# A change to a kernel

A Trainium2 kernel in raw Bass. Each change is traced through the code before it is run; then its result is given, and at the end why.

## The inputs

From the reference program:

~~~python
D_MODEL = 1024
BATCH = 1
SEQ = 1024
DEPTH = 1
DEC_BATCH = 8
DEC_SEQ = 8
PAST_LEN = 2048
PAGE_SIZE = 128
HEAD_DIM = 64
A_WIDTH = D_MODEL // 2
N_HEADS_A = A_WIDTH // HEAD_DIM
IDX_HEADS = 4
IDX_DIM = 64
IDX_SCALE = (IDX_HEADS * IDX_DIM) ** -0.5
ATT_SCALE = HEAD_DIM ** -0.5
TOPK_MAX = 256
Q_BLOCK = 128
REL_BUCKETS = 32
REL_MAX_DIST = 128
HEAD_B = 64
B_WIDTH = D_MODEL // 2
N_HEADS_B = B_WIDTH // HEAD_B
D_DECAY = 64
D_AAA = 64
D_GATE = 128
GN_EPS = 64e-5
D_FF = 4 * D_MODEL
RMS_EPS = 1e-6
RWKV_SPLIT = (B_WIDTH, D_DECAY, B_WIDTH, B_WIDTH, D_AAA, D_GATE)
RWKV_COLS = 3 * B_WIDTH + D_DECAY + D_AAA + D_GATE
RWKV_OFF = 3 * A_WIDTH + IDX_HEADS * IDX_DIM + IDX_DIM + IDX_HEADS
SPLIT_SIZES = (A_WIDTH, A_WIDTH, A_WIDTH, IDX_HEADS * IDX_DIM, IDX_DIM, IDX_HEADS, RWKV_COLS, D_MODEL, D_MODEL)
N_COLS = RWKV_OFF + RWKV_COLS + 2 * D_MODEL
kernel_name = 'hybrid_dsa_rwkv7_gated_step'
~~~

The reference program's inputs, by name, type and shape:

~~~text
x_prompt: float32 [1, 1024, 1024]
x_sample: float32 [8, 8, 1024]
cache_k: float32 [160, 128, 8, 64]
cache_v: float32 [160, 128, 8, 64]
cache_idx_k: float32 [160, 128, 64]
state_wkv: float32 [8, 8, 64, 64]
state_shift: float32 [8, 1024]
page_table: int32 [8, 16]
rel_bias: float32 [32, 8]
norm_mix: float32 [1024]
w_in: float32 [1024, 5700]
rwkv_mu: float32 [1792]
rwkv_w0: float32 [512]
rwkv_w2: float32 [64, 512]
rwkv_a0: float32 [512]
rwkv_a2: float32 [64, 512]
rwkv_g2: float32 [128, 512]
rwkv_k_k: float32 [512]
rwkv_k_a: float32 [512]
rwkv_r_k: float32 [8, 64]
rwkv_ln_w: float32 [512]
rwkv_ln_b: float32 [512]
w_branch_a: float32 [512, 1024]
w_branch_b: float32 [512, 1024]
w_out: float32 [1024, 1024]
norm_mlp: float32 [1024]
w_mlp_in: float32 [1024, 4096]
w_mlp_out: float32 [4096, 1024]
norm_final: float32 [1024]
~~~

## The kernel

This version passes the check below. Parts that the changes do not touch are left out, as marked.

~~~python
import itertools
from contextlib import ExitStack
import concourse.bass as bass
import numpy as np
from concourse import mybir
F32 = mybir.dt.float32
BF16 = mybir.dt.bfloat16
I32 = mybir.dt.int32
ALU = mybir.AluOpType
ACT = mybir.ActivationFunctionType
AX = mybir.AxisListType
ds = bass.ds
D = 1024
KO = D // 128
# ... lines 15 to 17 left out
NT = TP + TS
# ... lines 19 to 22 left out
HP = HA // 2
IH = 4
TOPK = 256
FF = 4 * D
# ... lines 27 to 32 left out
CH = [(0, 384), (384, 384), (768, 320)]
CHX = [(0, 384), (384, 384), (768, 328)]
class Prog:
    def __init__(self, nc, stack):
        self.nc, self.stack = nc, stack
        self.used = set()
# ... lines 39 to 43 left out
    def sb(self, name, shape, dt=F32, stack=None):
        return (stack or self.stack).enter_context(self.nc.sbuf_tensor(self._name(name), shape, dt))
    def ps(self, name, shape, stack):
        return stack.enter_context(self.nc.psum_tensor(self._name(name), shape, F32))
    def sem(self, name):
        self.sems.append(self.counts.enter_context(self.nc.semaphore(self._name(name))))
        return self.sems[-1]
    def stage(self, program, *args, **kw):
        self.sems = []
        with ExitStack() as self.counts:
            program(self.nc, self, *args, **kw)
            with self.nc.Block() as block:
                @block.sync
                def _(sp):
                    for s in self.sems:
                        sp.sem_clear(s)
    def dram(self, name, shape, dt=F32):
        return self.nc.dram_tensor(name, shape, dt, kind="Internal").ap()
class Chain:
    def __init__(self, eng, sem):
        self.eng, self.sem, self.n, self.seen = eng, sem, 0, 0
    def mark(self, ins):
        self.n += 1
        ins.then_inc(self.sem, 1)
# ... lines 68 to 71 left out
    def done(self, ins):
        self.mark(ins)
        self.wait()
# ... lines 75 to 80 left out
    p.ones = p.sb("ones", [128, 128])
# ... lines 82 to 101 left out
    own = ExitStack()
    xn = p.sb("x_rows", [128, 2, D], stack=own)
    ps = p.ps("xT_ps", [128, 2, 2, 512], own)
    x_in = [p.sem(f"x_in{b}") for b in range(2)]
    turned, kept = p.sem("x_turned"), p.sem("xT_kept")
    moved = [p.sem("x_moved_by_act"), p.sem("x_moved_by_dve")]
    xt_d = p.xt_d.rearrange("k p t -> p k t")
# ... lines 109 to 113 left out
            def load(n, b):
                sp.dma_start(xn[:, b, :], xp[ds(n * 128, 128), :]).then_inc(x_in[b], 16)
# ... lines 116 to 147 left out
        def evacuate(eng, copy, half):
            def one(n, b, rows):
                eng.wait_ge(turned, n + 1)
                src = ps[:, b, half, :].rearrange("p (k t) -> p k t", k=4)[:, :, 0:rows]
                copy(p.hT[:, half * 4:half * 4 + 4, ds(n * 128, rows)], src).then_inc(moved[half], 1)
            with eng.Fori(0, 4) as i:
                for b in range(2):
                    one(i * 2 + b, b, 128)
            one(8, 0, TS + NB)
        @block.scalar
        def _(act):
            evacuate(act, nc.scalar.copy, 0)
        @block.vector
        def _(dve):
            evacuate(dve, nc.vector.tensor_copy, 1)
def norm_t(nc, p, x, gain, out=None):
    own = ExitStack()
    out = x if out is None else out
    sq = p.sb("squares", [128, 4, 384], stack=own)
    rs = p.sb("rstd", [128, 3, 384], stack=own)
    ps = p.ps("sumsq_ps", [128, 3, 512], own)
    g = p.sb("gain", [128, KO], stack=own)
    eps = p.sb("eps", [128, 1], stack=own)
    g_in, squared, summed, rooted, chain = (p.sem(n) for n in ("gain_in", "squared", "summed", "rooted", "norm_chain"))
    with own, nc.Block() as block:
        @block.sync
        def _(sp):
            with nc.allow_non_contiguous_dma(reason="one gain per channel"):
                sp.dma_start(g[:, :], gain.rearrange("(k p) -> p k", p=128)).then_inc(g_in, 16)
        @block.gpsimd
        def _(pool):
            nc.gpsimd.memset(eps[:, :], 1e-6).then_inc(g_in, 1)
# ... lines 180 to 194 left out
        def _(pe):
            n = 0
            for c, (t0, w) in enumerate(CH):
                for k in range(KO):
                    pe.wait_ge(squared, n + 1)
                    nc.tensor.matmul(ps[:, c, 0:w], p.ones[:, :], sq[:, n % 4, 0:w], start=(k == 0),
                                     stop=(k == KO - 1)).then_inc(summed, 1)
                    n += 1
# ... lines 203 to 215 left out
    SLOTS = 4
    def __init__(self, nc, p, own, tag, chunks):
        self.nc, self.p, self.chunks = nc, p, chunks
        self.w = p.sb(f"w_{tag}", [128, self.SLOTS, KO * 128], stack=own)
        self.ps = p.ps(f"ps_{tag}", [128, 2, 3, 512], own)
        self.w_in = [p.sem(f"w_in_{tag}{s}") for s in range(self.SLOTS)]
        self.made = p.sem(f"made_{tag}")
        self.taken = [p.sem(f"taken_{tag}{s}") for s in range(2)]
    @staticmethod
    def nth(n, of=1, more=0):
        if isinstance(n, int):
            return n // of + more
        i, per, c = n
        return i * (per // of) + (c // of + more)
# ... lines 230 to 238 left out
        for c0, src in parts:
# ... lines 240 to 242 left out
    def multiply(self, pe, n, rhs, width=128, slices=KO, extra=0, last_slice=None):
# ... lines 244 to 249 left out
        for c, (t0, m) in enumerate(self.chunks):
# ... lines 251 to 256 left out
    def evacuate(self, eng, n, one):
        eng.wait_ge(self.made, self.nth(n, 1, 1))
        s = self.place(n) % 2
        for c, (t0, m) in enumerate(self.chunks):
            ins = one(c, self.ps[:, s, c, 0:m], slice(t0, t0 + m))
            if c == len(self.chunks) - 1:
                ins.then_inc(self.taken[s], 1)
class Keeper:
    def __init__(self, nc, p, own, tag, dense):
        self.nc, self.p, self.d = nc, p, dense
        self.stage = p.sb(f"stage_{tag}", [128, 2, NTX], stack=own)
        self.copied = p.sem(f"copied_{tag}")
        self.stored = [p.sem(f"stored_{tag}{b}") for b in range(2)]
    def keep(self, act, n, block, rows=128):
# ... lines 271 to 274 left out
        for c, (t0, m) in enumerate(d.chunks):
# ... lines 276 to 282 left out
    own = ExitStack()
# ... lines 284 to 287 left out
        def _(sp):
            for n in range(2):
                d.load(sp, n, (0, w_in[:, W_QI + n * 128:W_QI + n * 128 + 128]))
            d.load(sp, 2, (0, w_in[:, W_KI:W_KI + 68]))
        @block.tensor
        def _(pe):
            for n in range(3):
                d.multiply(pe, n, p.hT, 128 if n < 2 else 68)
        @block.scalar
        def _(act):
            for n in range(3):
                keeper.keep(act, n, B_QI + n, 128 if n < 2 else 68)
            act.wait_ge(keeper.stored[0], 32)
            act.wait_ge(keeper.stored[1], 16)
# ... lines 302 to 327 left out
    own = ExitStack()
# ... lines 329 to 335 left out
    dotted, relued, added, turned, rows_made, chain, stored = (
        p.sem(n) for n in ("dotted", "relued", "added", "kw_turned_s", "kw_rows", "score_chain", "idxk_stored"))
# ... lines 338 to 341 left out
        def _(sp):
            sp.dma_start(qi[:, :, :], p.proj[B_QI:B_QI + 2, :, 0:NT].rearrange("b p t -> p b t")).then_inc(ins_q, 16)
            for e in range(2):
                sp.dma_start(ki[64 * e:64 * e + 64, :], p.proj[B_KI, 0:64, 0:NT]).then_inc(ins_k, 16)
            sp.dma_start(kw[:, :], p.proj[B_KI, 0:68, 0:NT]).then_inc(ins_w, 16)
            sp.wait_ge(rows_made, 3)
            sp.dma_start(idxk_prompt.rearrange("b (i q) d -> q (b i) d", q=128), kn[:, 0:NI, 0:64]).then_inc(stored, 16)
            sp.dma_start(idxk_sample.rearrange("b t d -> (b t) d"), kn[0:TS, NI, 0:64]).then_inc(stored, 16)
            sp.wait_ge(stored, 32)
# ... lines 351 to 375 left out
        def _(act):
            for u, (i, h) in enumerate(units):
                act.wait_ge(dotted, u + 1)
                if u >= 4:
                    act.wait_ge(added, u - 3)
                m, n = (128, (i + 1) * 128) if i < NI else (TS, TS)
                nc.scalar.activation(rel[0:m, u % 4, 0:n], dots[0:m, u % 3, 0:n], ACT.Relu).then_inc(relued, 1)
# ... lines 383 to 415 left out
    own = ExitStack()
    pt = p.sb("page_ids", [1, NB * NPG], I32, stack=own)
    pages = p.sb("idx_pages", [128, 2, NPG * 64], stack=own)
    kt = p.sb("idx_keys_T", [128, 2, TP], stack=own)
# ... lines 420 to 427 left out
    page_in = [[p.sem(f"idx_page_in{b}_{by}") for by in ("sp", "act")] for b in range(2)]
    turned, kt_made, staged, dotted, weighed, summed, backed, kept, chain = (p.sem(n) for n in (
        "pages_turned", "kt_made", "qw_staged", "past_dotted", "past_weighed", "past_summed", "scores_backed",
        "scores_kept", "past_chain"))
    def load(eng, odd, b, s):
        for g in range(odd, NPG, 2):
            page = eng.value_load(pt[0:1, ds(b * NPG + g, 1)], min_val=0, max_val=cache_idx_k.shape[0] - 1)
            eng.dma_start(pages[:, s, g * 64:g * 64 + 64], cache_idx_k[ds(page, 1), :, :].rearrange("a p d -> (a p) d"))\
                .then_inc(page_in[s][odd], 16)
# ... lines 437 to 546 left out
    own = ExitStack()
# ... lines 548 to 563 left out
    bias = p.ps("bias_ps", [128, 2, 512], own)
    nb_in, nb_wide, nb_made, nb_sub, nb_kept = (p.sem("nb_" + n) for n in ("in", "wide", "made", "sub", "kept"))
    h_kept = p.sem("h_kept")
    chain, s_mask, m_kept = (p.sem(n) for n in ("select_chain", "sample_masked", "mask_kept"))
# ... lines 568 to 713 left out
def rwkv(nc, p, a, wkv_prompt, wkv_sample, const_d):
    own = ExitStack()
    w_in = a["w_in"]
    def sb(name, shape, dt=F32):
        return p.sb(name, shape, dt, stack=own)
    _, at = rwkv_constants()
# ... lines 720 to 722 left out
    low = sb("lora_in", [128, NTX])
    gd = sb("gate_in", [128, NTX])
    mul = sb("mu_lora", [128, 2])
# ... lines 726 to 735 left out
    mm = sb("chunk_middle", [128, NC])
# ... lines 737 to 739 left out
    kt, bt = dif[1], dif[0]
# ... lines 741 to 745 left out
    rows = sb("k_b_v_rows", [128, 4, 3, 128])
# ... lines 747 to 767 left out
    PB, XB, LO, HI = (4, 6), (5, 7), 2, 5
# ... lines 769 to 782 left out
    S = {n: p.sem("rw_" + n) for n in (*ROUND, "once_in", "lora_act", "lora_dve", "pool", "dve", "h_in", "gate_made",
                                       "gate_kept")}
    gate_w = [p.sem(f"rw_gate_w{b}") for b in range(2)]
    gate_out = [p.sem(f"rw_gate_out{b}") for b in range(2)]
    HS = [slice(64 * h, 64 * h + 64) for h in range(2)]
    Q = [slice(32 * q, 32 * q + 32) for q in range(4)]
# ... lines 789 to 795 left out
    with own, nc.Block() as block:
# ... lines 797 to 1174 left out
        def _(act):
# ... lines 1176 to 1271 left out
            for i in range(HP):
# ... lines 1273 to 1313 left out
                for c_, (t0, w) in enumerate(CH):
                    act.wait_ge(S["gn_var"], i * 3 + (3 if c_ == 0 else c_ + 1))
                    nc.scalar.activation(nrm[:, t0:t0 + w], B[:, LO + c_, 0:w], ACT.Sqrt, bias=eps_gn[:, 0:1],
                                         scale=1.0 / 64).then_inc(S["gn_root"], 1)
# ... lines 1318 to 1322 left out
        def _(dve):
# ... lines 1324 to 1389 left out
            def keep_x(i, L, l):
# ... lines 1391 to 1398 left out
                elif l < LV - 1:
                    to = xx[:, L, :, :, :].rearrange("p a n c -> p (a n) c")
# ... lines 1401 to 1550 left out
BUCKETS, MAX_DIST = 32, 128
NE, NW = 383, 384
SCALE = DH ** -0.5
def bucket_one_hot():
# ... lines 1555 to 1558 left out
    one = (np.arange(BUCKETS)[:, None] == b[None, :]).astype(np.float32)
    return np.ascontiguousarray(one[:, ::-1])
def weave(*streams):
    ahead = [[next(s), n, s] for n, s in enumerate(streams)]
    while ahead:
        first = min(ahead)
# ... lines 1565 to 1571 left out
def attention(nc, p, k_prompt, v_prompt, k_sample, v_sample, cache_k, cache_v, page_table):
    own = ExitStack()
    def sb(name, shape, dt=F32):
        return p.sb(name, shape, dt, stack=own)
# ... lines 1576 to 1599 left out
    T = p.ps("turn_ps", [128, 512], own)
# ... lines 1601 to 1604 left out
    OS, BK = M[:, 0:128], M[:, 128:256]
# ... lines 1606 to 1616 left out
    S = {n: p.sem("at_" + n) for n in names}
    k_in = [p.sem(f"at_k_in{j}") for j in range(2)]
    v_in = [p.sem(f"at_v_in{j}") for j in range(NQ)]
    HS = [slice(64 * h, 64 * h + 64) for h in range(2)]
# ... lines 1621 to 1628 left out
    with own, nc.Block() as block:
# ... lines 1630 to 1707 left out
        def _(pe):
# ... lines 1709 to 1713 left out
            def logits(G, n):
# ... lines 1715 to 1719 left out
                Q = i * NCH + P_BEFORE[t] + n
# ... lines 1721 to 1822 left out
            def sample_values(b, q_):
# ... lines 1824 to 1831 left out
                for g in range(q_ * QP, min(q_ * QP + QP, NPG + 1)):
                    for c in range(HP):
                        right = vp[:, g, c * 128:c * 128 + 128] if g < NPG else vn[:, c * 128:c * 128 + 128]
# ... lines 1835 to 1873 left out
        def _(act):
# ... lines 1875 to 1882 left out
            def keep_turned(i, key):
                n = i * NTURN + number[key]
                act.wait_ge(S["turned"], n + 1)
                if key[0] in "vk":
                    a = min(4, NI + 1 - 4 * key[1])
                    w = 128 if key[1] < 2 else TS
                    rows = vr if key[0] == "v" else kr
# ... lines 1890 to 1892 left out
                    dst, src = rows[0:w, 4 * key[1]:4 * key[1] + a, :], T[0:w, 0:a * 128]
                    src = src.rearrange("p (a c) -> p a c", a=a)
                else:
# ... lines 1896 to 1901 left out
                    dst, src = pt[:, m % 8, 0:w], T[:, 0:w]
# ... lines 1903 to 1932 left out
            def keep_keys():
                for J in range(NB * NQ):
                    b, j = divmod(J, NQ)
                    for c in (1, 3):
# ... lines 1937 to 1940 left out
                        nc.scalar.copy(ktb[:, J % 2, c, :], KT[:, 1, :]).then_inc(S["kt_act"], 1)
            def probs():
# ... lines 1943 to 1945 left out
                nc.scalar.copy(vn[0:TS, :], X[0:TS, :]).then_inc(S["vn_made"], 1)
# ... lines 1947 to 1960 left out
        def _(dve):
# ... lines 1962 to 1971 left out
            def keep_chunk(G, n, h):
# ... lines 1973 to 1975 left out
                Q = i * NCH + P_BEFORE[t] + n
# ... lines 1977 to 1996 left out
                last = mx[:, h, 0:1]
                if len(cut) == 3:
                    ch.done(V.tensor_scalar(mx[:, h, 3:4], mx[:, h, 1:2], mx[:, h, 2:3], None, ALU.max))
                    last = mx[:, h, 3:4]
                elif len(cut) == 2:
                    last = mx[:, h, 1:2]
                V.tensor_scalar(ng[:, s:s + 1], mx[:, h, 0:1], last, -1.0, ALU.max, ALU.mult).then_inc(S["kept"], 1)
# ... lines 2004 to 2008 left out
            def out(G):
                i, t = divmod(G, NI)
                dve.wait_ge(S["out_made"], G + 1)
                ch.done(V.tensor_copy(rb[:, :], O[:, 128:256]))
                V.tensor_tensor(p.att_t[:, i, t * 128:t * 128 + 128], O[:, 0:128], rb[:, :], ALU.mult)\
                    .then_inc(S["out_kept"], 1)
# ... lines 2015 to 2035 left out
            def keep_keys():
                for J in range(NB * NQ):
                    b, j = divmod(J, NQ)
                    for c in (0, 2):
                        yield b + 0.2 * j + 0.05 * c + 0.001
                        dve.wait_ge(S["k_turned"], J * HP + c + 1)
# ... lines 2042 to 2044 left out
            def mask(b, j):
# ... lines 2046 to 2048 left out
                if j == 0:
                    dve.wait_ge(S["mk_in"], (b + 1) * 16 * HP)
# ... lines 2051 to 2057 left out
                V.tensor_tensor_reduce(out=ls[:, s, j * W:j * W + W], in0=X[:, :], in1=mk[:, j * W:j * W + W],
                                       scale=1.0, scalar=NEG, op0=ALU.add, op1=ALU.max, accum_out=mxs[:, s, j:j + 1])\
# ... lines 2060 to 2079 left out
            def attend():
                for b in range(NB):
# ... lines 2082 to 2098 left out
                    V.tensor_scalar(ar[:, :], OS, ris[:, s:s + 1], None, ALU.mult).then_inc(S["rows"], 1)
                    yield b + 1.46
                    dve.wait_ge(S["back"], b + 1)
                    for h in range(2):
                        src = BK[HS[h], :].rearrange("p (c r) -> p c r", c=HP)[:, :, h * ST:h * ST + ST]
                        V.tensor_copy(p.att_t[HS[h], :, TP + b * ST:TP + b * ST + ST], src).then_inc(S["done"], 1)
            weave(prompt(), keep_keys(), sample(), attend())
            dve.wait_ge(S["done"], 2 * NB)
            dve.wait_ge(S["out_kept"], NI * HP)
def shift_rows(nc, p, shift_prompt, shift_sample):
    own = ExitStack()
    rows = p.sb("last_rows", [1 + NB, D], stack=own)
    ps = p.ps("last_rows_ps", [1 + NB, 2, 512], own)
    turned, kept, out = (p.sem("sh_" + n) for n in ("turned", "kept", "out"))
    with own, nc.Block() as block:
        @block.tensor
        def _(pe):
            for k in range(KO):
                ins = nc.tensor.transpose(ps[:, k // 4, (k % 4) * 128:(k % 4) * 128 + 128],
                                          p.hT[:, k, TP - 1:NT:ST], p.ident[:, :])
            ins.then_inc(turned, 1)
        @block.vector
        def _(dve):
            dve.wait_ge(turned, 1)
            nc.vector.tensor_copy(rows[:, :], ps[:, :, :].rearrange("p a c -> p (a c)")).then_inc(kept, 1)
        @block.sync
        def _(sp):
            sp.wait_ge(kept, 1)
# ... lines 2127 to 2244 stand in the diff
    gain_rows = p.sb("gain_of_columns", [128, D], stack=own)
    sq = p.sb("squares", [128, 2, D], stack=own)
    ss, rt, rv = (p.sb(n, [128, NI + 1], stack=own) for n in ("sum_of_squares", "root", "root_inverse"))
    eps = p.sb("eps", [128, 1], stack=own)
    ps = p.ps("y_ps", [128, 4, D], own)
    gain_in, eps_set, turned, squared, rooted, chain, kept = (
        p.sem("yo_" + n) for n in ("gain_in", "eps_set", "turned", "squared", "rooted", "chain", "kept"))
    out = [p.sem(f"yo_out{n}") for n in range(4)]
    yp = y_prompt.rearrange("b t d -> (b t) d")
    ys = y_sample.rearrange("b t d -> (b t) d")
    N = NI + 1
    W = [128] * NI + [TS]
    with own, nc.Block() as block:
        @block.gpsimd
        def _(pool):
            nc.gpsimd.memset(eps[:, :], 1e-6).then_inc(eps_set, 1)
        @block.tensor
        def _(pe):
            for n in range(N):
                if n >= 4:
                    pe.wait_ge(kept, n - 3)
                for k in range(KO):
                    ins = nc.tensor.transpose(ps[0:W[n], n % 4, k * 128:k * 128 + 128],
                                              x[:, k, n * 128:n * 128 + W[n]], p.ident[:, :])
                ins.then_inc(turned, 1)
        @block.scalar
        def _(act):
            def square(n):
                act.wait_ge(turned, n + 1)
                nc.scalar.activation(sq[0:W[n], n % 2, :], ps[0:W[n], n % 4, :], ACT.Square,
                                     accum_out=ss[0:W[n], n:n + 1]).then_inc(squared, 1)
            square(0)
            act.wait_ge(eps_set, 1)
            for n in range(N):
                if n + 1 < N:
                    square(n + 1)
                act.wait_ge(squared, n + 1)
                nc.scalar.activation(rt[0:W[n], n:n + 1], ss[0:W[n], n:n + 1], ACT.Sqrt, bias=eps[0:W[n], 0:1],
                                     scale=1.0 / D).then_inc(rooted, 1)
        @block.vector
        def _(dve):
            ch = Chain(dve, chain)
            dve.wait_ge(gain_in, 16)
            for n in range(N):
                dve.wait_ge(rooted, n + 1)
# ... lines 2290 to 2296 left out
        def _(sp):
            sp.dma_start(gain_rows[:, :], bass.AP(gain.tensor, 0, [[0, 128], [1, D]])).then_inc(gain_in, 16)
            for n in range(N):
                sp.wait_ge(kept, n + 1)
                dst = yp[n * 128:n * 128 + 128, :] if n < NI else ys
                sp.dma_start(dst, rows[0:W[n], n % 4, :]).then_inc(out[n % 4], 16)
            for s in range(4):
                sp.wait_ge(out[s], 16 * len(range(s, N, 4)))
def hybrid_step(nc, a, o, const_d, one_hot):
    stack = ExitStack()
    p = Prog(nc, stack)
    p.proj = p.dram("proj_T", (NBLK, 128, NTX))
    p.xt_d = p.dram("x_T", (KO, 128, NT))
    p.h_d = p.dram("h_T", (KO, 128, NT))
    p.bias_d = p.dram("bias_by_distance_d", (HA, 128, NW))
    p.rw_d = p.dram("rwkv_out_T", (HP, 128, NT))
    p.gate_d = p.dram("gates_T", (2 * KO, 128, NT))
    p.msk_d = p.dram("mask_of_sample", (NB, 2 * ST, NKS), BF16)
    with stack:
        p.stage(constants)
        p.mask = p.sb("mask", [128, M_OFF[-1]], BF16)
        with ExitStack() as first:
# ... lines 2319 to 2324 left out
            p.stage(causal_masks, first)
            p.stage(load_x, a["x_prompt"], a["x_sample"], a["state_shift"])
            p.stage(norm_t, p.hT, a["norm_mix"])
            p.stage(shift_rows, o["shift_prompt"], o["shift_sample"])
            p.stage(project_index, a["w_in"])
            p.stage(score_new, o["idxk_prompt"], o["idxk_sample"])
            p.stage(score_past, a["cache_idx_k"], a["page_table"])
            p.stage(project_and_select, a["w_in"], a["rel_bias"], one_hot)
        p.stage(rwkv, a, o["wkv_prompt"], o["wkv_sample"], const_d)
        p.att_t = p.sb("att_T", [128, HP, NT])
        with ExitStack() as seen:
            p.near = p.sb("near", [128, HA, 256], stack=seen)
            p.near_k = p.sb("near_of_sample", [128, 128 + ST], stack=seen)
# ... lines 2338 to 2348 stand in the diff
        "rwkv_k_a", "rwkv_r_k", "rwkv_ln_w", "rwkv_ln_b", "w_branch_a", "w_branch_b", "w_out", "norm_mlp",
        "w_mlp_in", "w_mlp_out", "norm_final"]
_OUTS = {"y_prompt": (1, TP, D), "y_sample": (NB, ST, D), "k_prompt": (1, TP, HA, DH), "v_prompt": (1, TP, HA, DH),
         "idxk_prompt": (1, TP, 64), "wkv_prompt": (1, 8, 64, 64), "shift_prompt": (1, D),
         "k_sample": (NB, ST, HA, DH), "v_sample": (NB, ST, HA, DH), "idxk_sample": (NB, ST, 64),
         "wkv_sample": (NB, 8, 64, 64), "shift_sample": (NB, D)}
def kernel(**inputs):
    import numpy as _np
    import concourse.bacc as _bacc
    from concourse import mybir as _mybir
    from concourse.bass_utils import run_bass_kernel_spmd as _run
    nc = _bacc.Bacc("TRN2", target_bir_lowering=False, num_devices=1)
    arrays, args = {}, {}
    for name in _INS:
        arr = _np.ascontiguousarray(inputs[name])
        arrays[f"in_{name}"] = arr
        args[name] = nc.dram_tensor(f"in_{name}", arr.shape, _mybir.dt.from_np(arr.dtype), kind="ExternalInput").ap()
# ... lines 2366 to 2373 left out
~~~

## The check

Each version is built for the chip and then run in the instruction-level simulator with its race detector on. The run must end, and the outputs must be finite and agree with the reference within bounds. A version can fail by a data race, a semaphore race, a deadlock, NaN or inf, wrong values, a read of memory that it has not written, or a refusal by the build. The simulator fills memory that was never written with NaN and refuses most reads of bytes that still belong to an earlier tile.

## Change 1, to the kernel above

~~~diff
--- before.py
+++ after.py
@@ -2127,118 +2127,336 @@
             sp.dma_start(shift_prompt, rows[0:1, :]).then_inc(out, 16)
             sp.dma_start(shift_sample, rows[1:1 + NB, :]).then_inc(out, 16)
             sp.wait_ge(out, 32)
-def merge_and_out(nc, p, x1, w_a, w_b, w_out):
+class Halves:
+    SLOTS, SUMS = 3, 2
+    STEPS = ("P1", "P2", "P5", "P6", "P3", "P7", "P4")
+    BANK = {"P1": 0, "P2": 1, "P5": 2, "P6": 0, "P3": 2, "P7": 0, "P4": 0}
+    OPENS = ("P1", "P2", "P5")
+    BY_ACT = ("P1", "P5", "P6", "P4")
+    BEFORE = {"P2": "P1", "P3": "P6", "P7": "P5"}
+    def __init__(self, nc, p, own, tag, kinds, kts):
+        self.nc, self.p, self.kinds, self.kts = nc, p, kinds, kts
+        self.w = p.sb(f"w_{tag}", [128, self.SLOTS, KO, 256], stack=own)
+        self.s = p.sb(f"w_sums_{tag}", [128, self.SUMS, 3, KO // 2, 128], stack=own)
+        self.ps = p.ps(f"ps_{tag}", [128, 2, 3, 512], own)
+        self.w_in = [p.sem(f"w_in_{tag}{s}") for s in range(self.SLOTS)]
+        self.made, self.by_act, self.by_dve = (p.sem(f"{n}_{tag}") for n in ("made", "kept_act", "kept_dve"))
+        self.summed = p.sem("summed_" + tag)
+        self.chain = p.sem("chain_" + tag)
+    def nth_made(self, u, step, c):
+        return 14 * u + 2 * self.STEPS.index(step) + c + 1
+    def nth_kept(self, u, step, c):
+        act = sum(8 for kind in self.kinds[:u] if kind == "keep")
+        dve = sum(6 if kind == "keep" else 14 for kind in self.kinds[:u])
+        keep = self.kinds[u] == "keep"
+        on_act = keep and step in self.BY_ACT
+        order = self.BY_ACT if on_act else [s for s in self.STEPS if not keep or s not in self.BY_ACT]
+        n = 2 * order.index(step) + c + 1
+        return (self.by_act, act + n) if on_act else (self.by_dve, dve + n)
+    def load(self, eng, u, src, m1, m2):
+        s = u % self.SLOTS
+        if u >= self.SLOTS:
+            eng.wait_ge(self.made, 14 * (u - self.SLOTS + 1))
+        k = src.shape[0] // 128
+        for n, m in enumerate((m1, m2)):
+            eng.dma_start(self.w[:, s, 0:k, 128 * n:128 * n + 128],
+                          src[:, m:m + 128].rearrange("(k p) c -> p k c", p=128)).then_inc(self.w_in[s], 16)
+    def sides(self, u):
+        s, kt = u % self.SLOTS, self.kts[u]
+        return (self.w[:, s, 0:kt, 0:128], self.w[:, s, kt:2 * kt, 0:128], self.w[:, s, 0:kt, 128:256],
+                self.w[:, s, kt:2 * kt, 128:256], *(self.s[:, u % self.SUMS, n, 0:kt, :] for n in range(3)))
+    def sum_weights(self, dve, ch, u):
+        V = self.nc.vector
+        a11, a12, a21, a22, s1, s2, s4 = self.sides(u)
+        dve.wait_ge(self.w_in[u % self.SLOTS], 32 * (u // self.SLOTS + 1))
+        ch.done(V.tensor_tensor(s1, a21, a22, ALU.add))
+        ch.mark(V.tensor_tensor(s2, s1, a11, ALU.subtract))
+        ch.done(V.tensor_tensor(a21, a11, a21, ALU.subtract))
+        V.tensor_tensor(s4, a12, s2, ALU.subtract).then_inc(self.summed, 1)
+    def multiply(self, pe, u, right, before=None):
+        a11, a12, s3, a22, s1, s2, s4 = self.sides(u)
+        left = {"P1": a11, "P2": a12, "P3": s4, "P4": a22, "P5": s1, "P6": s2, "P7": s3}
+        free = {"P1": (u - 1, "P4"), "P2": (u - 1, "P2"), "P5": (u - 1, "P3"), "P6": (u, "P1"), "P3": (u, "P5"),
+                "P7": (u, "P6"), "P4": (u, "P7")}
+        kt = self.kts[u]
+        pe.wait_ge(self.w_in[u % self.SLOTS], 32 * (u // self.SLOTS + 1))
+        for step in self.STEPS:
+            if step == "P5":
+                pe.wait_ge(self.summed, u + 1)
+            for c in range(2):
+                n, last = free[step]
+                if n >= 0:
+                    pe.wait_ge(*self.nth_kept(n, last, c))
+                for k in range(kt):
+                    if before and c == 0:
+                        before(step, k)
+                    ins = self.nc.tensor.matmul(self.ps[:, c, self.BANK[step], 0:272], left[step][:, k, :],
+                                                right[step][:, k, 272 * c:272 * c + 272],
+                                                start=(k == 0 and step in self.OPENS), stop=(k == kt - 1),
+                                                skip_group_check=True)
+                ins.then_inc(self.made, 1)
+    def out(self, eng, u, step, c):
+        eng.wait_ge(self.made, self.nth_made(u, step, c))
+        return self.ps[:, c, self.BANK[step], 0:272]
+    @staticmethod
+    def target(step, rows, c):
+        a = 272 * c
+        top, low = rows
+        return {"P1": top[:, a:a + 272], "P2": top[:, a:a + 272], "P6": top[:, 544 + a:816 + a],
+                "P3": top[:, 544 + a:816 + a], "P5": low[:, 544 + a:816 + a], "P7": low[:, 544 + a:816 + a],
+                "P4": low[:, a:a + 272]}[step]
+    def keep_by_act(self, act, u, rows):
+        for step in self.BY_ACT:
+            for c in range(2):
+                self.nc.scalar.copy(self.target(step, rows, c), self.out(act, u, step, c)).then_inc(self.by_act, 1)
+    def add_by_dve(self, dve, u, step, rows):
+        for c in range(2):
+            ps = self.out(dve, u, step, c)
+            if step in self.BEFORE:
+                dve.wait_ge(*self.nth_kept(u, self.BEFORE[step], c))
+            to = self.target(step, rows, c)
+            self.nc.vector.tensor_tensor(to, to, ps, ALU.add).then_inc(self.by_dve, 1)
+def right_sides(b, t1, t2, t4, kt):
+    b11, b21 = b[:, 0:kt, 0:544], b[:, kt:2 * kt, 0:544]
+    t3, b22 = b[:, 0:kt, 544:1088], b[:, kt:2 * kt, 544:1088]
+    return {"P1": b11, "P2": b21, "P3": b22, "P4": t4, "P5": t1, "P6": t2, "P7": t3}
+def merge_and_mlp(nc, p, x1, w_a, w_b, w_out, gain, w_1, w_2):
     own = ExitStack()
-    merged = p.sb("merged", [128, KO, NT], stack=own)
-    gate = p.sb("gates", [128, 4, NT], stack=own)
-    yb = p.sb("gated_b", [128, NT], stack=own)
-    rw_t = p.sb("rwkv_T", [128, HP, NT], stack=own)
-    d = Dense(nc, p, own, "mo", CH)
-    rw_in, x_in, merged_b = (p.sem("mo_" + n) for n in ("rw_in", "x_in", "b"))
-    gate_in = [p.sem(f"mo_gate_in{b}") for b in range(4)]
-    N = 2 * KO
+    H2, R, LO, HI = KO // 2, FF // D, slice(0, 544), slice(544, 1088)
+    A, BR, OUT, ML = 0, H2, 2 * H2, 3 * H2
+    N = ML + R * KO
+    d = Halves(nc, p, own, "mm", ["keep"] * (2 * H2) + ["add"] * H2 + (["keep"] * H2 + ["add"] * H2) * R,
+               [HP // 2] * (2 * H2) + [H2] * (H2 + R * KO))
+    merged = hid = p.sb("merged_then_hidden", [128, KO, NT], stack=own)
+    tm = p.sb("sums_of_right_sides", [128, 3, H2, 544], stack=own)
+    hm = p.sb("rwkv_T_and_gates_then_h_mlp", [128, KO, NT], stack=own)
+    rw_t, gate = hm[:, 0:HP, :], hm[:, HP:KO, :]
+    yb = p.sb("gated_b", [128, 2, NT], stack=own)
+    rs = p.sb("squares_then_rstd", [128, NT], stack=own)
+    g = p.sb("gain", [128, KO], stack=own)
+    eps = p.sb("eps", [128, 1], stack=own)
+    sq = p.ps("squares_ps", [128, 2, 512], own)
+    t1_x, t2_x = p.att_t[:, :, LO], p.att_t[:, :, HI]
+    t4_x = yb.rearrange("p a (b t) -> p (a b) t", b=2)
+    att_sums, rw_sums = tm[:, :, 0:HP // 2, :], tm[:, :, HP // 2:HP, :]
+    a_right = right_sides(p.att_t, att_sums[:, 0, :, :], att_sums[:, 1, :, :], att_sums[:, 2, :, :], HP // 2)
+    b_right = right_sides(rw_t, rw_sums[:, 0, :, :], rw_sums[:, 1, :, :], rw_sums[:, 2, :, :], HP // 2)
+    m_right = h_right = right_sides(merged, tm[:, 0, :, :], tm[:, 1, :, :], tm[:, 2, :, :], H2)
+    x_right = right_sides(hm, t1_x, t2_x, t4_x, H2)
+    rw_in, x_in, g_in, eps_set, a_sums, b_sums, a_gated, m_ready, hm_made, x_sums, squared, sq_added, summed, rooted, \
+        rstd, h_ready = (p.sem("mm_" + n) for n in (
+            "rw_in", "x_in", "g_in", "eps_set", "a_sums", "b_sums", "a_gated", "m_ready", "hm_made", "x_sums", "squared",
+            "sq_added", "summed", "rooted", "rstd", "h_ready"))
+    gate_in = [p.sem(f"mm_gate_in{n}") for n in range(2)]
     with own, nc.Block() as block:
         @block.sync
         def _(sp):
-            for n in range(3 * KO):
-                c = slice((n % KO) * 128, (n % KO) * 128 + 128)
-                d.load(sp, n, (0, (w_a, w_b, w_out)[n // KO][:, c]))
+            for u in range(2 * H2):
+                j = u % H2
+                d.load(sp, u, w_a if u < H2 else w_b, j * 128, (j + H2) * 128)
+                if u >= 2:
+                    if u - 2 < H2:
+                        sp.wait_ge(a_gated, u - 1)
+                    else:
+                        sp.wait_ge(m_ready, 2 * (u - 2 - H2) + 2)
+                for n in range(2):
+                    sp.dma_start(gate[:, 2 * (u % 2) + n, :], p.gate_d[KO * (u // H2) + j + H2 * n])\
+                        .then_inc(gate_in[u % 2], 16)
+                if u == 0:
+                    sp.dma_start(rw_t, p.rw_d.rearrange("c p t -> p c t")).then_inc(rw_in, 16)
+                if u == 2:
+                    sp.dma_start(x1[:, :, :], p.xt_d.rearrange("k p t -> p k t")).then_inc(x_in, 16)
+                    with nc.allow_non_contiguous_dma(reason="one gain per channel"):
+                        sp.dma_start(g[:, :], gain.rearrange("(k p) -> p k", p=128)).then_inc(g_in, 16)
+            for j in range(H2):
+                d.load(sp, OUT + j, w_out, j * 128, (j + H2) * 128)
+            for r in range(R):
+                for j in range(H2):
+                    d.load(sp, ML + r * KO + j, w_1, r * D + j * 128, r * D + (j + H2) * 128)
+                for j in range(H2):
+                    d.load(sp, ML + r * KO + H2 + j, w_2[r * D:r * D + D, :], j * 128, (j + H2) * 128)
+        @block.gpsimd
+        def _(pool):
+            nc.gpsimd.memset(eps[:, :], 1e-6).then_inc(eps_set, 1)
+            nc.gpsimd.memset(rs[:, :], 0.0).then_inc(eps_set, 1)
+        @block.tensor
+        def _(pe):
+            def wants(sem, n, step_, k_):
+                def before(step, k):
+                    if step == step_ and k == k_:
+                        pe.wait_ge(sem, n)
+                return before
+            def merged_ready(step, k):
+                if step in ("P1", "P2") and k == H2 - 1:
+                    pe.wait_ge(m_ready, 2 * H2 - (step == "P1"))
+            def norm_sums():
+                pe.wait_ge(sq_added, 4 * KO)
+                for c in range(4):
+                    if c >= 2:
+                        pe.wait_ge(rooted, c - 1)
+                    nc.tensor.matmul(sq[:, c % 2, 0:272], p.ones[:, :], rs[:, 272 * c:272 * c + 272], start=True,
+                                     stop=True).then_inc(summed, 1)
+            def x_ready(step, k):
+                if step in ("P1", "P2") and k == H2 - 1:
+                    pe.wait_ge(hm_made, 2 * H2 - (step == "P1"))
+                if step == "P5" and k == 0:
+                    pe.wait_ge(x_sums, H2)
+                if step == "P6" and k == 0:
+                    norm_sums()
+            for j in range(H2):
+                d.multiply(pe, A + j, a_right, wants(a_sums, 4, "P5", 0) if j == 0 else None)
+            pe.wait_ge(rw_in, 16)
+            for j in range(H2):
+                d.multiply(pe, BR + j, b_right, wants(b_sums, 4, "P5", 0) if j == 0 else None)
+            for j in range(H2):
+                d.multiply(pe, OUT + j, m_right, merged_ready if j == 0 else None)
+            for r in range(R):
+                def hidden_ready(step, k):
+                    if step in ("P1", "P2") and k == H2 - 1:
+                        pe.wait_ge(h_ready, 2 * H2 * (r + 1) - (step == "P1"))
+                for j in range(H2):
+                    d.multiply(pe, ML + r * KO + j, x_right, x_ready if r == 0 and j == 0 else None)
+                for j in range(H2):
+                    d.multiply(pe, ML + r * KO + H2 + j, h_right, hidden_ready if j == 0 else None)
         @block.scalar
         def _(act):
-            for n in range(N):
-                if n >= 4:
-                    act.wait_ge(d.taken[n % 2], (n - 4) // 2 + 1)
-                act.dma_start(gate[:, n % 4, :], p.gate_d[n]).then_inc(gate_in[n % 4], 16)
-                if n == 1:
-                    act.dma_start(rw_t[:, :, :], p.rw_d.rearrange("c p t -> p c t")).then_inc(rw_in, 16)
-            act.dma_start(x1[:, :, :], p.xt_d.rearrange("k p t -> p k t")).then_inc(x_in, 16)
-        @block.tensor
-        def _(pe):
-            for n in range(KO):
-                d.multiply(pe, n, p.att_t, slices=HP)
-            pe.wait_ge(rw_in, 16)
-            for n in range(KO, N):
-                d.multiply(pe, n, rw_t, slices=HP)
-            pe.wait_ge(merged_b, 3 * KO)
-            for n in range(N, N + KO):
-                d.multiply(pe, n, merged)
+            for j in range(H2):
+                d.keep_by_act(act, A + j, (merged[:, j, :], merged[:, j + H2, :]))
+            for j in range(H2):
+                if j:
+                    act.wait_ge(m_ready, 2 * j)
+                d.keep_by_act(act, BR + j, (yb[:, 0, :], yb[:, 1, :]))
+            act.wait_ge(g_in, 16)
+            def scaled(n):
+                nc.scalar.mul(hm[:, n, :], x1[:, n, :], g[:, n:n + 1]).then_inc(hm_made, 1)
+            n_sq = 0
+            for j in range(H2):
+                act.wait_ge(*d.nth_kept(OUT + j, "P3", 1))
+                scaled(j)
+                act.wait_ge(*d.nth_kept(OUT + j, "P4", 1))
+                scaled(j + H2)
+                for n in (j, j + H2):
+                    for c in range(4):
+                        if n_sq >= 2:
+                            act.wait_ge(sq_added, n_sq - 1)
+                        nc.scalar.activation(sq[:, c % 2, 0:272], x1[:, n, 272 * c:272 * c + 272], ACT.Square)\
+                            .then_inc(squared, 1)
+                        n_sq += 1
+            act.wait_ge(eps_set, 1)
+            for c in range(4):
+                act.wait_ge(summed, c + 1)
+                nc.scalar.activation(rs[:, 272 * c:272 * c + 272], sq[:, c % 2, 0:272], ACT.Sqrt, bias=eps[:, 0:1],
+                                     scale=1.0 / D).then_inc(rooted, 1)
+            for r in range(R):
+                for j in range(H2):
+                    d.keep_by_act(act, ML + r * KO + j, (hid[:, j, :], hid[:, j + H2, :]))
         @block.vector
         def _(dve):
             V = nc.vector
-            for n in range(N):
-                col, g = merged[:, n % KO, :], gate[:, n % 4, :]
-                dve.wait_ge(gate_in[n % 4], 16 * (n // 4) + 16)
-                if n < KO:
-                    d.evacuate(dve, n, lambda c, ps, t: V.tensor_tensor(col[:, t], ps, g[:, t], ALU.mult))
-                else:
-                    if n > KO:
-                        dve.wait_ge(merged_b, 3 * (n - KO))
-                    d.evacuate(dve, n, lambda c, ps, t: V.tensor_tensor(yb[:, t], ps, g[:, t], ALU.mult))
-                    dve.wait_ge(d.taken[n % 2], n // 2 + 1)
-                    for c, (t0, m) in enumerate(CH):
-                        V.tensor_tensor(col[:, t0:t0 + m], col[:, t0:t0 + m], yb[:, t0:t0 + m], ALU.add)\
-                            .then_inc(merged_b, 1)
+            ch = Chain(dve, d.chain)
+            def half_sums(b, sums, kt, sem):
+                b11, b12, b21, b22 = b[:, 0:kt, LO], b[:, 0:kt, HI], b[:, kt:2 * kt, LO], b[:, kt:2 * kt, HI]
+                t1, t2, t4 = (sums[:, n, :, :] for n in range(3))
+                V.tensor_tensor(t1, b12, b11, ALU.subtract).then_inc(sem, 1)
+                dve.wait_ge(sem, 1)
+                V.tensor_tensor(t2, b22, t1, ALU.subtract).then_inc(sem, 1)
+                V.tensor_tensor(b12, b22, b12, ALU.subtract).then_inc(sem, 1)
+                dve.wait_ge(sem, 2)
+                V.tensor_tensor(t4, b21, t2, ALU.subtract).then_inc(sem, 1)
+            def upper_sums(top, low, t1, t2):
+                ch.done(V.tensor_tensor(t1, top[:, HI], top[:, LO], ALU.subtract))
+                ch.mark(V.tensor_tensor(t2, low[:, HI], t1, ALU.subtract))
+                ch.done(V.tensor_tensor(top[:, HI], low[:, HI], top[:, HI], ALU.subtract))
+            d.sum_weights(dve, ch, 0)
+            half_sums(p.att_t, att_sums, HP // 2, a_sums)
+            for j in range(H2):
+                u, rows = A + j, (merged[:, j, :], merged[:, j + H2, :])
+                d.add_by_dve(dve, u, "P2", rows)
+                d.sum_weights(dve, ch, u + 1)
+                if j == 1:
+                    dve.wait_ge(rw_in, 16)
+                    half_sums(rw_t, rw_sums, HP // 2, b_sums)
+                for step in ("P3", "P7"):
+                    d.add_by_dve(dve, u, step, rows)
+                dve.wait_ge(gate_in[u % 2], 32 * (u // 2) + 32)
+                dve.wait_ge(*d.nth_kept(u, "P7", 1))
+                dve.wait_ge(*d.nth_kept(u, "P4", 1))
+                ch.mark(V.tensor_tensor(rows[0], rows[0], gate[:, 2 * (u % 2), :], ALU.mult))
+                V.tensor_tensor(rows[1], rows[1], gate[:, 2 * (u % 2) + 1, :], ALU.mult).then_inc(a_gated, 1)
+            dve.wait_ge(a_gated, H2)
+            for j in range(H2):
+                u, rows = BR + j, (yb[:, 0, :], yb[:, 1, :])
+                top, low, (gt, gl) = merged[:, j, :], merged[:, j + H2, :], (gate[:, 2 * (u % 2) + n, :] for n in range(2))
+                d.add_by_dve(dve, u, "P2", rows)
+                d.sum_weights(dve, ch, u + 1)
+                for step in ("P3", "P7"):
+                    d.add_by_dve(dve, u, step, rows)
+                dve.wait_ge(gate_in[u % 2], 32 * (u // 2) + 32)
+                dve.wait_ge(*d.nth_kept(u, "P7", 1))
+                ch.mark(V.tensor_tensor(rows[0], rows[0], gt, ALU.mult))
+                ch.done(V.tensor_tensor(rows[1][:, HI], rows[1][:, HI], gl[:, HI], ALU.mult))
+                V.tensor_tensor(top, top, rows[0], ALU.add).then_inc(m_ready, 1)
+                ch.mark(V.tensor_tensor(low[:, HI], low[:, HI], rows[1][:, HI], ALU.add))
+                dve.wait_ge(*d.nth_kept(u, "P4", 1))
+                ch.done(V.tensor_tensor(rows[1][:, LO], rows[1][:, LO], gl[:, LO], ALU.mult))
+                ch.mark(V.tensor_tensor(low[:, LO], low[:, LO], rows[1][:, LO], ALU.add))
+                dve.wait_ge(m_ready, 2 * j + 1)
+                upper_sums(top, low, tm[:, 0, j, :], tm[:, 1, j, :])
+                V.tensor_tensor(tm[:, 2, j, :], low[:, LO], tm[:, 1, j, :], ALU.subtract).then_inc(m_ready, 1)
             dve.wait_ge(x_in, 16)
-            for n in range(N, N + KO):
-                col = x1[:, n - N, :]
-                d.evacuate(dve, n, lambda c, ps, t: V.tensor_tensor(col[:, t], col[:, t], ps, ALU.add))
-            for s in range(2):
-                dve.wait_ge(d.taken[s], N // 2 + KO // 2)
-def mlp(nc, p, x1, hm, w_1, w_2):
-    own = ExitStack()
-    hid = p.sb("hidden", [128, KO, NT], stack=own)
-    d = Dense(nc, p, own, "ml", CH)
-    squared = p.sem("ml_squared")
-    R, PER = FF // D, 2 * KO
-    with own, nc.Block() as block:
-        @block.sync
-        def _(sp):
-            def load(i, n):
-                first = isinstance(i, int)
-                for j in range(KO):
-                    d.load(sp, n(j), (0, w_1[:, j * 128:j * 128 + 128] if first else w_1[:, ds(i * D + j * 128, 128)]))
-                for j in range(KO):
-                    c = slice(j * 128, j * 128 + 128)
-                    d.load(sp, n(KO + j), (0, w_2[0:D, c] if first else w_2[ds(i * D, D), c]))
-            load(0, lambda j: j)
-            with sp.Fori(1, R) as i:
-                load(i, lambda j: (i, PER, j))
-        @block.tensor
-        def _(pe):
-            def blocks(i, n):
-                for j in range(KO):
-                    d.multiply(pe, n(j), hm)
-                for j in range(KO):
-                    if j == 0:
-                        pe.wait_ge(squared, i * KO + (KO - 1))
-                    d.multiply(pe, n(KO + j), hid,
-                               last_slice=(lambda: pe.wait_ge(squared, i * KO + KO)) if j == 0 else None)
-            blocks(0, lambda j: j)
-            with pe.Fori(1, R) as i:
-                blocks(i, lambda j: (i, PER, j))
-        @block.scalar
-        def _(act):
-            def hidden(i, n):
-                for j in range(KO):
-                    d.evacuate(act, n(j), lambda c, ps, t: nc.scalar.activation(hid[:, j, t], ps, ACT.Relu))
-                    act.wait_ge(d.taken[j % 2], d.nth(n(j), 2, 1))
-                    nc.scalar.activation(hid[:, j, :], hid[:, j, :], ACT.Square).then_inc(squared, 1)
-            hidden(0, lambda j: j)
-            with act.Fori(1, R) as i:
-                hidden(i, lambda j: (i, PER, j))
-        @block.vector
-        def _(dve):
-            def add(n):
-                for j in range(KO):
-                    d.evacuate(dve, n(KO + j), lambda c, ps, t: nc.vector.tensor_tensor(x1[:, j, t], x1[:, j, t], ps,
-                                                                                       ALU.add))
-            add(lambda j: j)
-            with dve.Fori(1, R) as i:
-                dve.wait_ge(d.taken[0], i * KO)
-                dve.wait_ge(d.taken[1], i * KO)
-                add(lambda j: (i, PER, j))
-            for s in range(2):
-                dve.wait_ge(d.taken[s], R * KO)
+            dve.wait_ge(eps_set, 2)
+            for j in range(H2):
+                u, top, low = OUT + j, hm[:, j, :], hm[:, j + H2, :]
+                for step in d.STEPS:
+                    d.add_by_dve(dve, u, step, (x1[:, j, :], x1[:, j + H2, :]))
+                    if step == "P5":
+                        d.sum_weights(dve, ch, u + 1)
+                dve.wait_ge(hm_made, 2 * j + 2)
+                upper_sums(top, low, t1_x[:, j, :], t2_x[:, j, :])
+                V.tensor_tensor(t4_x[:, j, :], low[:, LO], t2_x[:, j, :], ALU.subtract).then_inc(x_sums, 1)
+                for n in range(8):
+                    q = 8 * j + n
+                    dve.wait_ge(squared, q + 1)
+                    if q >= 4:
+                        dve.wait_ge(sq_added, q - 3)
+                    a = 272 * (n % 4)
+                    V.tensor_tensor(rs[:, a:a + 272], rs[:, a:a + 272], sq[:, n % 2, 0:272], ALU.add)\
+                        .then_inc(sq_added, 1)
+            def scaled_square(a, t):
+                ch.done(V.scalar_tensor_tensor(out=a, in0=a, scalar=0.0, in1=rs[:, t], op0=ALU.max, op1=ALU.mult))
+                return V.tensor_tensor(a, a, a, ALU.mult)
+            for r in range(R):
+                for j in range(H2):
+                    u = ML + r * KO + j
+                    top, low = rows = (hid[:, j, :], hid[:, j + H2, :])
+                    d.add_by_dve(dve, u, "P2", rows)
+                    d.sum_weights(dve, ch, u + 1)
+                    if r == 0 and j == 0:
+                        for c in range(4):
+                            dve.wait_ge(rooted, c + 1)
+                            a = rs[:, 272 * c:272 * c + 272]
+                            V.reciprocal(a, a).then_inc(rstd, 1)
+                    d.add_by_dve(dve, u, "P3", rows)
+                    dve.wait_ge(*d.nth_kept(u, "P3", 1))
+                    if r == 0 and j == 0:
+                        dve.wait_ge(rstd, 4)
+                    scaled_square(top, slice(0, NT)).then_inc(h_ready, 1)
+                    d.add_by_dve(dve, u, "P7", rows)
+                    dve.wait_ge(*d.nth_kept(u, "P7", 1))
+                    ch.mark(scaled_square(low[:, HI], HI))
+                    dve.wait_ge(h_ready, 2 * (r * H2 + j) + 1)
+                    upper_sums(top, low, tm[:, 0, j, :], tm[:, 1, j, :])
+                    dve.wait_ge(*d.nth_kept(u, "P4", 1))
+                    ch.done(scaled_square(low[:, LO], LO))
+                    V.tensor_tensor(tm[:, 2, j, :], low[:, LO], tm[:, 1, j, :], ALU.subtract).then_inc(h_ready, 1)
+                for j in range(H2):
+                    u = ML + r * KO + H2 + j
+                    dve.wait_ge(*d.nth_kept(u - KO if r else OUT + j, "P4", 1))
+                    for step in d.STEPS:
+                        d.add_by_dve(dve, u, step, (x1[:, j, :], x1[:, j + H2, :]))
+                        if step == "P5" and u + 1 < N:
+                            d.sum_weights(dve, ch, u + 1)
+            dve.wait_ge(*d.nth_kept(N - 1, "P4", 1))
 def norm_rows_out(nc, p, x, gain, y_prompt, y_sample):
     own = ExitStack()
     rows = p.sb("y_rows", [128, 4, D], stack=own)
@@ -2338,11 +2556,8 @@
             p.stage(attention, o["k_prompt"], o["v_prompt"], o["k_sample"], o["v_sample"], a["cache_k"], a["cache_v"],
                     a["page_table"])
         x1 = p.sb("x1", [128, KO, NT])
-        p.stage(merge_and_out, x1, a["w_branch_a"], a["w_branch_b"], a["w_out"])
-        with ExitStack() as last:
-            hm = p.sb("h_mlp", [128, KO, NT], stack=last)
-            p.stage(norm_t, x1, a["norm_mlp"], hm)
-            p.stage(mlp, x1, hm, a["w_mlp_in"], a["w_mlp_out"])
+        p.stage(merge_and_mlp, x1, a["w_branch_a"], a["w_branch_b"], a["w_out"], a["norm_mlp"], a["w_mlp_in"],
+                a["w_mlp_out"])
         p.stage(norm_rows_out, x1, a["norm_final"], o["y_prompt"], o["y_sample"])
 _INS = ["x_prompt", "x_sample", "cache_k", "cache_v", "cache_idx_k", "state_wkv", "state_shift", "page_table",
         "rel_bias", "norm_mix", "w_in", "rwkv_mu", "rwkv_w0", "rwkv_w2", "rwkv_a0", "rwkv_a2", "rwkv_g2", "rwkv_k_k",
~~~

### Trace

1. Hunks, in order.
 - `merge_and_out` and `mlp` go. `Halves` arrives: three weight slots, two sum slots, `ps` [128,2,3,512] (6 PSUM banks), semaphores `w_in`, `made`, `kept_act`, `kept_dve`, `summed`, `chain`.
 - `right_sides` maps the seven products to right operands.
 - `merge_and_mlp` holds `merged`/`hid`, `tm` [128,3,4,544], `hm` (first `rw_t` and `gate`), `yb`, `rs`, `g`, `eps`, `sq` (2 banks), and sync, pool, tensor, scalar and vector programs.
 - `hybrid_step` calls it in place of three stages, and the separate `h_mlp` is gone.

2. Algebra. With A = W transposed, `sum_weights` gives S1=A21+A22, S2=S1-A11, S3=A11-A21 and S4=A12-S2. `half_sums` gives T1=B12-B11, T2=B22-T1, T3=B22-B12 and the negated T4, B21-T2. Bank 0 holds P1, then P1+P6, +P7, +P4; bank 2 holds P5, then P5+P3. Targets: top low half P1+P2; top high half (P1+P6)+(P5+P3); low high half P5+(P1+P6+P7); low low half the full bank 0. These are the four Winograd quadrants. P6 has `start` false onto bits that P1 set, so it adds, as the Trainium skill's PSUM page states. Correct.

3. PSUM: 6 banks + 2 banks = 8 of 8; 272 fp32 is 1088 B, inside one bank. SBUF per partition: w 24576, s 12288, merged 34816, tm 26112, hm 34816, yb 8704, rs 4352, about 36 for g and eps: 145700. Adding x1 34816 and att_t 17408 gives 197924; ones 512 gives 198436. The limit is about 208 KiB, leaving about 14,400 for the mask and other constants. Eight causal tiles in bf16 would be 4608 × 2 = 9216, leaving about 5,200. `M_OFF` and the remaining constants are left out, so this is likely to fit but not proven.

4. Counts. `nth_made` is 14u+2·index+c+1: unit 0 P1 gives 1 and 2, P4 gives 13 and 14. A keep unit gives 8 ACT increments (P1, P5, P6, P4) and 6 DVE (P2, P3, P7); an add unit gives 14 DVE. Unit 8 (first add) has DVE base 48, matching 8·6. `kinds` and `kts` are both 44 long. `free` makes P6 wait for P1's read, P7 for P6's, P4 for P7's, P3 for P5's, and P1 of the next unit for P4's. No bank is written while read.

5. Weight slots. Does a load overwrite weights in use? Load 3 waits `made` ≥ 14, the end of unit 0; load 43 waits 14·41, the end of unit 40, which used the same slot 1. DVE's in-place `a21` is covered because P5 waits `summed` ≥ u+1 before the unit can end. Sum slot (u+1)%2 is rewritten only after DVE has seen `made` of unit u's P2 or P5, past all of unit u-1. Both close.

6. Gates and `yb`. Load u=2 waits `a_gated` ≥ 1, u=5 waits 4, u=6 waits `m_ready` ≥ 2 and u=7 waits 4; each covers the unit two back. DVE waits `gate_in[u % 2]` 32·(u//2)+32, for u=7 that is 128 = four pairs of DMAs. ACT rewrites `yb` for j=1 after `m_ready` ≥ 2, the last increment of j=0, which follows a chain wait. Closed.

7. `tm` has several tenants. `att_sums` is `tm[:, :, 0:HP // 2, :]`, rows 0 and 1. `rw_sums` is `tm[:, :, HP // 2:HP, :]`, rows 2 and 3, since HP = 8/2 = 4. `m_right` takes all four rows. `half_sums(rw_t, rw_sums, ...)` during A unit 1 writes rows 2-3 while PE uses rows 0-1: disjoint. In the B loop at j=0 and j=1 DVE writes `tm[:, 0, j, :]`, rows 0 and 1; it has already seen `made` of a B unit, so all A reads are finished. Also clean.

8. What of j=2? The rw sums must survive until the last B unit, u = BR+3 = 7. After unit 6, DVE runs `upper_sums(top, low, tm[:, 0, j, :], tm[:, 1, j, :])` and then writes `tm[:, 2, j, :]`, with j=2. That is row 2 of all three sums. Unit 7 on PE uses `b_right`, where P5 with k=0 reads `rw_sums[:, 0, 0, :]` = `tm[:, 0, 2, :]`, P6 reads `tm[:, 1, 2, :]` and P4 reads `tm[:, 2, 2, :]`. These are the very bytes.

9. Is there an order between them? DVE before the write waits kept(6, P7), kept(6, P4), its chain and `m_ready` ≥ 5. None of these depends on any matmul of unit 7. PE for unit 7 P1 waits kept(6, P4), which ACT signals; P2 waits kept(6, P2); P5 waits `summed` ≥ 8, raised by `sum_weights(u + 1)` early in DVE's trip j=2, and kept(6, P3), also earlier than the write. P6 waits kept(7, P1), from ACT, and that waits only for PE and `m_ready` ≥ 6.

10. That last wait deserves a correction to the picture: ACT runs `act.wait_ge(m_ready, 2 * j)`, for j=3 that is 6, before keeping unit 7's P1. `m_ready` 6 comes from the final `tm[:, 2, 2, :]` write. So P6 and P4 of unit 7 always follow the overwrite and read merged's sums instead of rwkv's: wrong operands in every schedule. P5 has no such wait, since its `free` is kept(6, P3), so its reads of `tm[:, 0, 2, :]` are unordered against DVE's write: a write-after-read race. No `before` hook exists for it, as only j=0 passes one. At j=3 the row 3 writes follow kept(7, P4), hence all of PE's B reads; only row 2 is hit.

11. Remaining places. Norm: `sq_added` reaches 32 = 4·KO; ACT's square n_sq waits `sq_added` ≥ n_sq-1, so a bank is free before reuse; `norm_sums` waits 32, and c=2,3 wait `rooted` 1,2. `t1_x`, `t2_x` in `att_t` and `t4_x` in `yb` are written in the OUT phase, after the last A and B readers. Relu times rstd then squared equals the reference form, since rstd is positive. In the MLP rounds `tm` is rewritten only after DVE has seen `made` of a later keep unit, so the earlier `h_right` reads are finished. No wait cycle appears.

12. Weighing. The reuse of `tm` row 2 while B unit 7 still needs it is the fault. It yields wrong P6 and P4 always, but these show only as values compared at the end. The unordered pair, DVE writing `tm[:, 0, 2, :]` against PE's unit 7 P5 reads, is reached first and the race detector reports it. The space total is a lesser risk. The forecast is a data race, with wrong values next.

Verdict before the run: it fails with a data race (chance of passing: 3 in 100).

### Result

The version failed with a data race.

~~~text
RaceCondition: Single-core race (core 0)
WRITE(sums_of_right_sides) without proper synchronization with prior op READ(sums_of_right_sides) which is PE instruction #9546, but this WRITE is only synchronized with PE instructions through #9537.
Prior Instruction I-20797 :  PE Matmult wait:S[kept_dve_mm]>=39 out=[dt.float32@ps_mm_set+1024:[[3072, 128], [1, 272]]] in=[dt.float32@sums_of_right_sides_set+1088:[[6528, 128], [1, 272]], dt.float32@w_sums_mm_set+1536:[[3072, 128], [1, 128]]] start_tensor_calc=True stop_tensor_calc=False tile_size=(128, 128) tile_position=(0, 0) 
Current Instruction I-24181 : DVE TensorTensor wait:S[mm_m_ready]>=5 out=[dt.float32@sums_of_right_sides_set+1088:[[6528, 128], [1, 544]]] in=[dt.float32@merged_then_hidden_set+2720:[[8704, 128], [1, 544]], dt.float32@merged_then_hidden_set+2176:[[8704, 128], [1, 544]]] op=AluOpType.subtract  update:S[chain_mm]++1
~~~

## Trying a fix

Steps 8 to 10 found it: the DVE write, I-24181 waiting `m_ready` >= 5, is `tm[:, 0, 2, :]` of the B trip j=2 (offset 1088 = 2·544); the PE read #9546, I-20797, is unit 7's P5, beyond #9537. Row 2 must stay until unit 7's P4 is kept.

~~~diff
--- before.py
+++ after.py
@@ -2302,5 +2302,4 @@
                 if step == "P5" and k == 0:
                     pe.wait_ge(x_sums, H2)
-                if step == "P6" and k == 0:
                     norm_sums()
             for j in range(H2):
@@ -2400,8 +2399,17 @@
                 dve.wait_ge(*d.nth_kept(u, "P4", 1))
                 ch.done(V.tensor_tensor(rows[1][:, LO], rows[1][:, LO], gl[:, LO], ALU.mult))
-                ch.mark(V.tensor_tensor(low[:, LO], low[:, LO], rows[1][:, LO], ALU.add))
                 dve.wait_ge(m_ready, 2 * j + 1)
-                upper_sums(top, low, tm[:, 0, j, :], tm[:, 1, j, :])
-                V.tensor_tensor(tm[:, 2, j, :], low[:, LO], tm[:, 1, j, :], ALU.subtract).then_inc(m_ready, 1)
+                ins = V.tensor_tensor(low[:, LO], low[:, LO], rows[1][:, LO], ALU.add)
+                if HP // 2 <= j < H2 - 1:
+                    ins.then_inc(m_ready, 1)
+                    continue
+                ch.mark(ins)
+                for i in ((j,) if j < HP // 2 else range(HP // 2, H2)):
+                    top, low = merged[:, i, :], merged[:, i + H2, :]
+                    upper_sums(top, low, tm[:, 0, i, :], tm[:, 1, i, :])
+                    ins = V.tensor_tensor(tm[:, 2, i, :], low[:, LO], tm[:, 1, i, :], ALU.subtract)
+                    if i < j:
+                        ch.mark(ins)
+                ins.then_inc(m_ready, 1)
             dve.wait_ge(x_in, 16)
             dve.wait_ge(eps_set, 2)
~~~

Row 2's sums now follow kept(7, P4); `m_ready` still reaches 6 once `yb` is free, and 8 at the end. The patch also mends a hidden deadlock: unit 12's P6 waits for ACT to keep P1 before `norm_sums`, while ACT first waits `summed`. Calling it at P5 breaks that cycle, since P5's waits need nothing kept of unit 12. No space is added. Other hidden faults and the numeric bounds remain the risk. Chance of passing: 77 in 100.

The patched version passed the check.

The run confirms that both hunks together pass; neither was tested alone, so the deadlock hunk is not proven, and the patched version was not run on a chip. The patch cures the race. It gives up the overlap of row 2's sums with unit 7. Inside the call, `norm_sums` also waits `sq_added` 32 and `rooted` 1 and 2; ACT and DVE raise these without anything kept of unit 12. By the code, calling it before unit 12's `multiply` would also serve; that was not run.

## Why change 1 failed

The deciding rule is from the code and message: a rewrite by another engine needs a wait that covers the last reader. Before the change `merge_and_out` kept no sums of right sides. PE read `att_t`, `rw_t` and `merged` from separate buffers.

A chip would be harmed. By the code, ACT keeps unit 7's P1 only after `m_ready` 6, so P6 and P4 always read the overwritten row.

The second fault's rule, from the code and not shown by a run: a wait before a hook must not need what the hook itself sets free.

The trace in hindsight. The forecast was right. Steps 8 to 10 decided it: they name the reader, the writer and the missing order, and the message shows the same pair. Step 11 is false: "No wait cycle appears." PE's P6 in unit ML waits kept(ML, P1) before `before(step, k)` calls `norm_sums`, while ACT waits `summed` 1 before `keep_by_act` of that unit. The patched version moves the call to P5. Step 3's remainder of about 5,200 bytes rested on left-out constants. The build went through, so that space doubt is settled for the failing version.

To carry over. When one buffer gets several tenants in successive phases, take each row and check that the new tenant's first write waits for the old tenant's last read, across the phase boundary. When a hook runs inside a loop, check which waits stand before it, and that the other engines can raise those semaphores without anything that the hook itself signals.
